# A change to a kernel

A Trainium2 kernel in raw Bass. Each change is traced through the code before it is run; then its result is given, and at the end why.

## The inputs

From the reference program:

~~~python
D_MODEL = 1024
BATCH = 1
SEQ = 256
DEPTH = 1
DEC_BATCH = 8
DEC_SEQ = 1
PAST_LEN = 2048
PAGE_SIZE = 128
D_CONV = D_MODEL
CONV_W = 3
D_SSM = D_MODEL
SSM_H = 16
SSM_GROUPS = D_SSM // SSM_H
STATE_N = 64
DT_MIN = 0.001
DT_MAX = 0.1
N_EXPERTS = 64
TOP_K = 8
N_ROUTE_GROUPS = 8
TOPK_GROUPS = 4
D_EXPERT = 256
D_SHARED = 256
ROUTED_SCALE = 2.5
LN_EPS = 1e-5
ALPHA = (2.0 * DEPTH) ** 0.25
BETA = (8.0 * DEPTH) ** -0.25
D_IN = 3 * D_CONV + D_SSM + 2 * D_MODEL
kernel_name = "hybrid_shortconv_s5_moe_decode_step"
F32 = jnp.float32
~~~

The reference program's inputs, by name, type and shape:

~~~text
x_prompt: float32 [1, 256, 1024]
x_sample: float32 [8, 1, 1024]
state_conv: float32 [1, 8, 2, 1024]
state_ssm_re: float32 [1, 8, 64, 64]
state_ssm_im: float32 [1, 8, 64, 64]
w_in: float32 [1, 1024, 6144]
b_in: float32 [1, 6144]
conv_w: float32 [1, 3, 1024]
w_conv_out: float32 [1, 1024, 1024]
a_re: float32 [1, 64, 64]
a_im: float32 [1, 64, 64]
log_dt: float32 [1, 64]
ssm_b_re: float32 [1, 64, 64, 16]
ssm_b_im: float32 [1, 64, 64, 16]
ssm_c_re: float32 [1, 64, 16, 64]
ssm_c_im: float32 [1, 64, 16, 64]
ssm_d: float32 [1, 1024]
w_glu: float32 [1, 1024, 1024]
b_glu: float32 [1, 1024]
w_ssm_out: float32 [1, 1024, 1024]
w_o: float32 [1, 1024, 1024]
ln1_g: float32 [1, 1024]
ln1_b: float32 [1, 1024]
w_router: float32 [1, 1024, 64]
router_bias: float32 [1, 64]
w_gate: float32 [1, 64, 1024, 256]
w_up: float32 [1, 64, 1024, 256]
w_down: float32 [1, 64, 256, 1024]
ws_gate: float32 [1, 1024, 256]
ws_up: float32 [1, 1024, 256]
ws_down: float32 [1, 256, 1024]
ln2_g: float32 [1, 1024]
ln2_b: float32 [1, 1024]
~~~

## The kernel

This version passes the check below. Parts that the changes do not touch are left out, as marked.

~~~python
from contextlib import ExitStack
import numpy as np
import concourse.bass as bass
from concourse import mybir
ALU = mybir.AluOpType
ACT = mybir.ActivationFunctionType
AX = mybir.AxisListType
F32 = mybir.dt.float32
I32 = mybir.dt.int32
BF16 = mybir.dt.bfloat16
P = 128
D = 1024
KC = D // P
LP = 256
NS = 8
T = LP + NS
G, H, N = 64, 16, 64
NT = G * N // P
# ... lines 19 to 24 left out
E = 64
F = 256
FC = F // P
TOPK, RG, TOPG = 8, 8, 4
# ... lines 29 to 31 left out
ALPHA = 2.0 ** 0.25
TC = 3
# ... lines 34 to 44 left out
V_BIN = 0
V_BGLU = V_BIN + 6 * KC
V_CW = V_BGLU + KC
V_D = V_CW + 3 * KC
V_LN = V_D + KC
# ... lines 50 to 53 left out
NV = V_RB + E
# ... lines 55 to 59 left out
class Steps:
    def __init__(self, eng, sem):
        self.eng, self.sem, self.n = eng, sem, 0
    def did(self, ins):
        ins.then_inc(self.sem, 1)
        self.n += 1
        return self.n
    def settle(self):
        self.eng.wait_ge(self.sem, self.n)
def build(nc, x_t, w_front, vecs, b_sm, c_sm, h0, conv_state, w_router, w_gu, w_dn,
          o_y, o_conv_p, o_conv_s, o_ssm_p, o_ssm_s):
    with ExitStack() as ctx:
        def sb(name, shape, dt=F32):
            return ctx.enter_context(nc.sbuf_tensor(name, shape, dt))
        def sem(name):
            return ctx.enter_context(nc.semaphore(name))
# ... lines 76 to 86 left out
        SLOTS = 4
# ... lines 88 to 93 left out
        SHARED_BANKS = (7, 4, 5, 1)
        TOTAL_BANK = 3
        LAST_BANKS = (3, 6, 1, 7, 0, 5, 4, 3)
        vec = sb("vec", [P, NV])
        ident = sb("ident", [P, P])
        ones = sb("ones", [P, P])
        tri = sb("tri", [P, P])
        tri16 = sb("tri16", [P, P], BF16)
        ones16 = sb("ones16", [P, P], BF16)
        mu = sb("mu", [P, 3, T])
        sml = sb("sml", [P, 24, NT])
        cst = sb("cst", [P, KC, 2, NS])
        rounds = sb("rounds", [P, 2], I32)
# ... lines 107 to 113 stand in the diff
        low = sb("low", [P, 6 * D])
        high = sb("high", [P, 2 * NT * T + 4096 + 2 * NT * SEG + NT * ROW + 2 * NT * 32 + 2 * NT * NS])
        b_in_sm, bb, bT = carve(low[:], (2, NT, 32), (2, NT, 32), (2, KC, P))
# ... lines 117 to 119 left out
            high[:], (2, NSEG, NT, ROW), (2, 4, UNIT * LP), (NT, SEG), (NT, SEG), (NT, ROW), (2, NT, 32), (2, NT, NS))
        x_rows, xg, dn_6, y_flat = carve(low[:], (D,), (KC, P), (FC, D), (2 * D,))
# ... lines 122 to 127 stand in the diff
        xrow = [y_flat[:, 0:D], y_flat[:, D:2 * D], y_rest]
        scores, rt = carve(xg.rearrange("p k s -> p (k s)"), (TC, E), (4, TC, E))
        top8, cmp, before, scores_t = carve(x_rows, (TC, RG, 8), (TC, RG, RG), (RG, RG), (2 * P,))
        gu_5, = carve(ring[:].rearrange("p s k m -> p (s k m)"), (KC, 2 * F))
        dn_4, = carve(bgb[:].rearrange("p k t -> p (k t)"), (FC, D))
        dn_5, = carve(us[:].rearrange("p k t -> p (k t)"), (FC, D))
        dn_7, = carve(xcb[:].rearrange("p k t -> p (k t)"), (FC, D))
        SLOT_PAIRS = ((4, 5), (0, 1), (2, 3))
        DOWN_PAIRS = ((4, 5), (0, 1), (2, 3), (7, 5), (0, 1), (2, 3))
        gu = [gu_ring[:, i] for i in range(SLOTS)] + [gu_4, gu_5]
        dn = [dn_ring[:, i] for i in range(SLOTS)] + [dn_4, dn_5, dn_6, dn_7]
        val_flat, pos, s_flat, iota, pk_flat, small, group, token_no, sw_flat = carve(
            xT[:].rearrange("p k t -> p (k t)"), (TC * E * 3,), (TC, E), (2 * TC * SL,), (2, SL), (TC * E // 2,), (64,), (3, TC, RG), (T,), (T,))
        val, = carve(val_flat.bitcast(BF16), (TC, E, 2, 3))
        S, = carve(s_flat.bitcast(BF16), (2, TC, 2 * SL))
        sw, = carve(sw_flat.bitcast(BF16), (2, T))
        pk, = carve(pk_flat.bitcast(BF16), (TC, E))
        wr_g = y_flat[:, D:D + KC * E].rearrange("p (k e) -> p k e", k=KC)
        HT = T - P
        logits_t = y_flat[:, D + KC * E:D + KC * E + HT]
# ... lines 148 to 161 stand in the diff
        s_vec, s_b, s_c, s_h0, s_cst = (sem(n) for n in ("vec_loaded", "b_loaded", "c_loaded", "h0_loaded", "cst_loaded"))
        slot_loaded = [sem(f"slot{i}_loaded") for i in range(RING)]
# ... lines 164 to 170 left out
        acc_ready = sem("acc_ready")
# ... lines 172 to 199 left out
        centered = sem("centered")
# ... lines 201 to 203 left out
        mean_parts = sem("first_mean_parts_ready")
        squares_summed = sem("first_squares_summed")
# ... lines 206 to 212 stand in the diff
        bias_out = sem("router_bias_out")
# ... lines 214 to 220 stand in the diff
        xrow_ready = sem("xrow_ready")
        rows_stored = sem("rows_stored")
# ... lines 223 to 227 left out
        shared_gu = sem("shared_gu")
        shared_mid = sem("shared_gu_first_halves")
        shared_silu = sem("shared_silu")
        shared_h = sem("shared_h")
# ... lines 232 to 242 left out
        xg_ready = sem("xg_ready")
# ... lines 244 to 268 left out
        y_ready = sem("y_ready")
        stored = sem("stored")
# ... lines 271 to 284 left out
        with nc.Block() as block:
            PER_TURN = 6
# ... lines 287 to 294 left out
            SHARED_AT = (None, (0, 1), (2,), (3,), (4,), (5,), (6, 7))
            @block.sync
            def _(sp):
                for i in range(X_PARTS):
# ... lines 299 to 301 left out
                    if i == 0:
                        sp.dma_start(vec[:], vecs).then_inc(s_vec, 16)
# ... lines 304 to 311 left out
                def load_gu(s, w, halves=range(2)):
                    for h in halves:
                        sp.dma_start(gu[s][:, HC * h:HC * h + HC], w[:, HC * 2 * F * h:HC * 2 * F * (h + 1)]).then_inc(gu_in[s][h], 16)
                parts = [("gu", 2, 0), ("dn", 2, 0), ("gu", 3, 1), ("dn", 3, 1), ("gu", 0, 4), ("dn", 4, 2), ("gu", 4, 2), ("dn", 5, 3), ("gu", E, 3), ("dn", E, 6)]
                pieces = [(kind, e, s, h) for kind, e, s in parts for h in range(2 if kind == "gu" else 1)]
                for n in range(RING, STRIPS):
# ... lines 318 to 321 left out
                    if n == CONV + RING:
                        sp.wait_ge(u_ready, 1)
                        sp.dma_start(o_conv_p, cgb[:, :, LP - 2:LP]).then_inc(conv_stored, 16)
                        sp.dma_start(o_conv_s[:, :, 0], cst[:, :, 1]).then_inc(conv_stored, 16)
                        sp.dma_start(o_conv_s[:, :, 1], cgb[:, :, LP:T]).then_inc(conv_stored, 16)
                    if n == GLU + 2:
                        sp.wait_ge(fin_ready, 4)
                        sp.dma_start(o_ssm_p, sml[:, 18:20]).then_inc(ssm_stored, 16)
                        sp.dma_start(o_ssm_s, h0s).then_inc(ssm_stored, 16)
                        sp.wait_ge(y_ready_ssm, KC)
                        sp.dma_start(wr, w_router).then_inc(router_loaded, 16)
                    if n > GLU + 2 and (len(pieces) > 1 or n == STRIPS - 1):
# ... lines 334 to 336 left out
                        if kind == "gu":
# ... lines 338 to 341 left out
                sp.wait_ge(weights_summed, KC)
                load_gu(5, w_gu[1])
# ... lines 344 to 350 stand in the diff
                    sp.dma_start(x_dram[c * P:c * P + tok[c]], xrow[c][0:tok[c]]).then_inc(rows_stored, 16)
                sp.wait_ge(shared_mid, 1)
                sp.wait_ge(gathered[0], 16)
                load_gu(3, w_gu[5], [0])
                sp.wait_ge(shared_gu, 2 * FC)
                load_gu(3, w_gu[5], [1])
                def refill(it, slots, downs, experts):
                    for h, through in enumerate((gu_mid, gu_done)):
                        sp.wait_ge(through, it + 1)
                        for s, e in zip(slots, experts):
                            sp.dma_start(gu[s][:, HC * h:HC * h + HC], w_gu[bass.ds(e, 1), :, HC * 2 * F * h:HC * 2 * F * (h + 1)].rearrange("o p f -> (o p) f")).then_inc(gu_in[s][h], 16)
                    sp.wait_ge(dn_done, it + 1)
                    for s, e in zip(downs, experts):
                        if s is not None:
# ... lines 365 to 369 left out
                with sp.Fori(0, refills) as q:
                    for k in range(5, 5 + PER_TURN):
# ... lines 372 to 378 stand in the diff
            @block.gpsimd
            def _(pool):
# ... lines 381 to 383 left out
                st.settle()
                pool.affine_select(out=ident[:], in_=ones[:], pattern=[[-1, P]], compare_op=ALU.is_equal,
# ... lines 386 to 391 stand in the diff
                    pool.wait_ge(demod_done, k + 1)
                    pool.tensor_tensor(prompt_part(0, k), half_prod(k, 0), half_prod(k, 1), ALU.add)
# ... lines 394 to 399 left out
                for k in range(KC):
                    pool.tensor_scalar(wr_g[:, k], wr[:, k], vec[:, V_LN + k:V_LN + k + 1], None, ALU.mult).then_inc(gained, 1)
                pool.wait_ge(glu_ready, 1)
                pool.memset(scores_t, 0.5).then_inc(scores_cleared, 1)
                pool.affine_select(out=before, in_=ones[:, 0:RG * RG].rearrange("p (g h) -> p g h", g=RG), pattern=[[1, RG], [-1, RG]],
                                   compare_op=ALU.is_gt, fill=0.0, base=0, channel_multiplier=0).then_inc(before_ready, 1)
                for k in range(1, POOL_SQUARES):
# ... lines 407 to 409 left out
                    pool.tensor_tensor(sq[:, 0], sq[:, 0], sq[:, k], ALU.add).then_inc(squares_summed, 1)
# ... lines 411 to 416 left out
                pool.iota(tokid, pattern=[[P, TC]], base=1, channel_multiplier=1, allow_small_or_imprecise_dtypes=True).then_inc(iotas_ready, 1)
# ... lines 418 to 422 left out
                pool.tensor_copy(val[:, :, :, 1, 0], tokid[:, 0:1].rearrange("p (c o) -> p c o", o=1).broadcast_to([P, TC, E])).then_inc(constants_ready, 1)
                pool.iota(token_no, pattern=[[1, T]], base=1, channel_multiplier=0, allow_small_or_imprecise_dtypes=True).then_inc(numbers_ready, 1)
                pool.wait_ge(rows_stored, 16 * TC)
                pool.wait_ge(gathers_cleared, 1)
                last_x = pool.to_reg(T - 1)
                def gather(u):
                    pool.sem_inc(rows_moved, 1)
# ... lines 430 to 448 left out
                pool.tensor_tensor(four_sums, acc[:, 0:HC], acc[:, HC:KC], ALU.add).then_inc(channels_summed, 1)
# ... lines 450 to 453 left out
                for k in range(1, POOL_SQUARES):
# ... lines 455 to 457 left out
                    pool.tensor_tensor(sq[:, 0], sq[:, 0], sq[:, k], ALU.add).then_inc(last_squares_summed, 1)
            @block.scalar
            def _(act):
                act.wait_ge(before_ready, 1)
                act.activation(tri16[:], tri[:], ACT.Copy).then_inc(tri_ready, 1)
                act.wait_ge(angles_ready, 1)
                act.activation(sml[:, 8:10], sml[:, 8:10], ACT.Sin).then_inc(sines_ready, 1)
                act.wait_ge(s_vec, 16)
                def projected(n, out, func):
                    act.wait_ge(strips_done, n + 1)
                    act.activation(out[:, n % KC], psum[:, 6 + n % 2, 0:T], func,
                                   bias=vec[:, V_BIN + n:V_BIN + n + 1]).then_inc(bank_free[n % 2], 1)
# ... lines 470 to 472 left out
                for r in range(2):
                    act.activation(bT[:, r].rearrange("p (a c) s -> p a (c s)", a=2), psum[:, 2 * r:2 * r + 2, :], ACT.Copy).then_inc(bt_ready, 1)
# ... lines 475 to 487 left out
                def gelu(c):
                    act.wait_ge(y_used, c + 1)
                    act.activation(us[:, c], us[:, c], ACT.Gelu_apprx_tanh).then_inc(z_ready, 1)
                for n in range(CONV - 1, GLU):
                    if n >= CONV:
                        act.wait_ge(strips_done, n + 1)
                        act.activation(bgb[:, n % KC], psum[:, 6 + n % 2, 0:T], ACT.Copy).then_inc(bank_free[n % 2], 1)
# ... lines 495 to 497 left out
                for n in range(GLU, SSM):
                    act.wait_ge(strips_done, n + 1)
                    act.activation(xcb[:, n % KC], psum[:, 6 + n % 2, 0:T], ACT.Sigmoid,
                                   bias=vec[:, V_BGLU + n % KC:V_BGLU + n % KC + 1]).then_inc(bank_free[n % 2], 1)
                def squares(nth, src):
                    if nth == 0:
                        act.activation(sml[0:1, 22, 0:1], ones[0:1, 0:1], ACT.Abs_reciprocal_sqrt)
# ... lines 505 to 541 stand in the diff
                        act.wait_ge(shared_h, FC)
                    else:
                        act.wait_ge(hx_ready, it)
                    act.activation(sil_sl, psum[:, GU_BANK, 0:F], ACT.Silu).then_inc(silu_done, 1)
                    act.wait_ge(h_turned, it + 1)
# ... lines 547 to 552 stand in the diff
                        act.wait_ge(last_dn, 2)
                        act.wait_ge(row_means, 1)
                        for q in range(QUARTERS):
                            cols = slice(D // QUARTERS * q, D // QUARTERS * (q + 1))
                            act.activation(y_rest[:, cols], psum[:, 4 + q // 2, D // QUARTERS * (q % 2):D // QUARTERS * (q % 2 + 1)], ACT.Identity,
                                           bias=row_bias, scale=gain[:, u]).then_inc(last_rows, 1)
# ... lines 559 to 561 left out
                    act.activation(y_terms[:, 0], psum[:, 4:6].rearrange("p b f -> p (b f)"), ACT.Copy, scale=gain[:, u]).then_inc(first_term, 1)
                    act.wait_ge(rest_ready, it + 1)
                    act.activation(y_terms[:, 1], y_rest, ACT.Copy).then_inc(second_term, 1)
                visit(0, 0, first=True)
                with act.Fori(0, turns) as q:
                    for k in range(1, 1 + PER_TURN):
                        visit(q * PER_TURN + k, k % 2)
                visit(turns * PER_TURN + 1, 1, last=True)
# ... lines 570 to 576 stand in the diff
                def do(ins):
                    st.did(ins)
                    st.settle()
                V = vec
                a_re, a_im, ldt = (V[:, c:c + NT] for c in (V_ARE, V_AIM, V_LDT))
                S_ = [sml[:, i] for i in range(24)]
# ... lines 583 to 595 left out
                dve.wait_ge(s_vec, 16)
# ... lines 597 to 608 left out
                dve.sem_inc(angles_ready, 1)
# ... lines 610 to 674 left out
                def turned_back(c, r):
                    for j in range(2):
# ... lines 677 to 679 left out
                        nth = 4 * c + 2 * r + j
# ... lines 681 to 684 left out
                        dve.wait_ge(bx_ready, nth + 1)
# ... lines 686 to 713 left out
                dve.sem_inc(scanned, 1)
# ... lines 715 to 741 left out
                def convolution():
# ... lines 743 to 746 left out
                    dve.sem_inc(u_ready, 1)
# ... lines 748 to 763 left out
                    dve.sem_inc(v_ready, 1)
# ... lines 765 to 780 left out
                for n in range(GLU, SSM):
                    dve.wait_ge(bank_free[n % 2], n // 2 + 1)
                    dve.tensor_tensor(cgb[:, n % KC], us[:, n % KC], xcb[:, n % KC], ALU.mult).then_inc(glu_ready, 1)
# ... lines 784 to 789 left out
                def residual(n):
                    dve.wait_ge(strips_done, n + 1)
                    dve.scalar_tensor_tensor(xcb[:, n % KC], xT[:, n % KC], ALPHA, psum[:, 6 + n % 2, 0:T], ALU.mult, ALU.add).then_inc(bank_free[n % 2], 1)
# ... lines 793 to 801 left out
                for n in range(OUT, STRIPS - 1):
# ... lines 803 to 811 left out
                    if n + 2 == STRIPS - 1:
                        sum_inputs(3, KC)
                        dve.sem_inc(mean_parts, 1)
                for b in range(2):
                    dve.wait_ge(bank_free[b], STRIPS // 2 - b)
                def center(nth, src, n):
                    dve.wait_ge(stat_out, 2 * nth + 1)
                    dve.scalar_tensor_tensor(src[:, n], psum[:, MEAN_BANK[nth], 0:T], -1.0 / D, src[:, n], ALU.mult, ALU.add).then_inc(centered, 1)
                def deviation(nth):
                    dve.wait_ge(centered, KC * (nth + 1))
                    dve.wait_ge(stat_out, 2 * nth + 2)
                    do(dve.tensor_scalar(mu[:, 0], psum[:, SQUARE_BANK[nth], 0:T], 1.0 / D, EPS, ALU.mult, ALU.add))
                    dve.sem_inc(var_ready, 1)
                    dve.wait_ge(std_ready, nth + 1)
                    do(dve.scalar_tensor_tensor(mu[:, 2], mu[:, 1], -0.5, mu[:, 0], ALU.mult, ALU.mult))
                    do(dve.tensor_tensor(mu[:, 2], mu[:, 2], mu[:, 1], ALU.mult))
                    do(dve.scalar_tensor_tensor(mu[:, 0], mu[:, 2], 1.5, mu[:, 1], ALU.add, ALU.mult))
                biased, masked, left, picked = (rt[:, i] for i in range(4))
                gs, rank, cnt = (group[:, i] for i in range(3))
                total, cm, over = small[:, 30:33], small[:, 33:34], small[:, 34:38]
                dve.wait_ge(stat_out, 1)
# ... lines 833 to 849 stand in the diff
                do(dve.tensor_tensor(biased, scores_in, rb, ALU.add))
                for c in range(TC):
                    for g in range(RG):
                        st.did(dve.max(top8[:, c, g], biased[:, c, g * EG:g * EG + EG]))
                st.settle()
                dve.wait_ge(before_ready, 2)
                do(dve.tensor_tensor(gs, top8[:, :, :, 0], top8[:, :, :, 1], ALU.add))
                me = gs.rearrange("p c (g o) -> p c g o", o=1).broadcast_to([P, TC, RG, RG])
                other = gs.rearrange("p c (o g) -> p c o g", o=1).broadcast_to([P, TC, RG, RG])
                earlier = before.rearrange("p (o g) h -> p o g h", o=1).broadcast_to([P, TC, RG, RG])
# ... lines 860 to 875 left out
                dve.wait_ge(constants_ready, 3 + TC)
# ... lines 877 to 879 left out
                dve.sem_inc(picks_ready, 1)
# ... lines 881 to 884 left out
                def select(u, pair, nth):
                    p2 = pos[:, :, bass.ds(pair * 2, 2)]
                    dve.tensor_tensor(S[:, u].rearrange("p c (j s) -> p c j s", j=2),
                                      iota[:, u].rearrange("p (c j s) -> p c j s", c=1, j=1).broadcast_to([P, TC, 2, SL]),
                                      p2.rearrange("p c (j s) -> p c j s", s=1).broadcast_to([P, TC, 2, SL]), ALU.is_equal).then_inc(select_ready, 1)
                    dve.wait_ge(select_ready, nth)
# ... lines 891 to 917 left out
                dve.sem_inc(lists_ready, 1)
# ... lines 919 to 921 left out
                do(dve.tensor_tensor(wts, wts, total.rearrange("p (c o) -> p c o", o=1).broadcast_to([P, TC, E]), ALU.mult))
# ... lines 923 to 926 left out
                dve.sem_inc(weights_ready, 1)
                for u in range(2):
                    dve.wait_ge(weights_out, u + 1)
# ... lines 930 to 939 stand in the diff
                def add(n, first, bank):
                    dve.wait_ge(combined, first + (n + 1))
                    dve.tensor_tensor(acc[:, n], acc[:, n], psum[:, bank, 0:T], ALU.add).then_inc(added, 1)
                def visit(it, u, before=None, last=False):
# ... lines 944 to 953 left out
                    if last:
                        dve.wait_ge(channels_summed, 3)
                        dve.wait_ge(rows_read, 1)
                        do(dve.tensor_tensor(gain_sum, row_sum[:, 0], gain[:, 1 - u], ALU.mult))
# ... lines 958 to 963 stand in the diff
                            add(n, before, SUM_BANKS[n % SUMS])
                    dve.wait_ge(silu_done, it + 1)
                    dve.tensor_tensor(h_sl, sil_sl, psum[:, GU_BANK, F:2 * F], ALU.mult).then_inc(hx_ready, 1)
                    if before is not None:
                        for n in range(SUMS, KC):
                            add(n, before, SUM_BANKS[n % SUMS])
# ... lines 970 to 983 left out
                dve.wait_ge(acc_ready, KC)
                dve.sem_inc(added, 1)
                with dve.Fori(0, turns) as q:
                    for k in range(1, 1 + PER_TURN):
                        visit(q * PER_TURN + k, k % 2, before=q * (PER_TURN * KC) + KC * (k - 1))
                visit(turns * PER_TURN + 1, 1, before=turns * (PER_TURN * KC), last=True)
# ... lines 990 to 992 left out
                for n in range(KC):
                    dve.scalar_tensor_tensor(acc[:, n], psum[:, MEAN_BANK[1], 0:T], -1.0 / D, acc[:, n], ALU.mult, ALU.add).then_inc(sum_centered, 1)
# ... lines 995 to 998 left out
                for n in range(KC):
                    dve.wait_ge(sum_centered, n + 1)
                    dve.wait_ge(combined, last + (n + 1))
# ... lines 1002 to 1008 stand in the diff
                    if n >= 2:
                        pe.wait_ge(slot_loaded[n % RING], strip_count(n))
                        pe.wait_ge(bank_free[n % 2], n // 2)
                    for k in range(KC):
                        if rhs_ready is not None:
# ... lines 1014 to 1021 left out
                        if between is not None:
                            between(k)
                def state_inputs(c, r):
                    nth = 4 * c + 2 * r
                    if r == 0:
                        pe.wait_ge(bank_free[c % 2], c // 2 + 1)
                    if nth > 1:
                        pe.wait_ge(bx_used, nth - 1)
                    for i in range(PB):
                        rows = slice(32 * i, 32 * i + 32)
# ... lines 1032 to 1043 left out
                def keep_warm(n, bank):
                    for _ in range(n):
                        pe.matmul(psum[:, bank, 0:P], ident[:], ident[:], start=True, stop=True)
# ... lines 1047 to 1057 left out
                for n in range(CG, GLU):
# ... lines 1059 to 1065 left out
                    strip(n, xT if n < CONV else xcb, between=inputs_between if X_FROM <= n < X_FROM + KC else None)
# ... lines 1067 to 1070 left out
                for n in range(GLU, SSM):
                    strip(n, us, rhs_ready=z_ready if n == GLU else None)
                for n in range(SSM, OUT):
                    strip(n, cgb, rhs_ready=glu_ready if n == SSM else None)
                for n in range(OUT, STRIPS):
                    if n == STRIPS - 1:
                        pe.wait_ge(mean_parts, 1)
                        pe.matmul(psum[:, MEAN_BANK[0], 0:T], ones[:], mu[:, 2], start=True, stop=True).then_inc(stat_out, 1)
                    strip(n, bgb, rhs_ready=m_ready if n == OUT else None)
                def logits(first, end):
# ... lines 1081 to 1087 stand in the diff
                    pe.matmul(psum[:, SQUARE_BANK[0], 0:T], ones[:], sq[:, k], start=(k == POOL_SQUARES), stop=False)
                pe.wait_ge(squares_summed, POOL_SQUARES - 1)
                pe.matmul(psum[:, SQUARE_BANK[0], 0:T], ones[:], sq[:, 0], start=False, stop=True).then_inc(stat_out, 1)
                pe.wait_ge(gained, KC)
                logits(0, KC).then_inc(logits_ready, 1)
# ... lines 1093 to 1099 stand in the diff
                    for c, (half, at) in enumerate(((0, 0), (1, 0), (1, P))):
                        rows = slice(E * half, E * half + E)
                        ins = pe.transpose(scores_in[:, c], scores_t[rows, at:at + P], ident[rows, rows])
# ... lines 1103 to 1130 stand in the diff
                for c in range(TC + 1):
                    for b in range(min(c + 1, TC)):
                        ins = pe.matmul(psum[:, 6, c * E:c * E + E] if c < TC else psum[:, TOTAL_BANK, 0:E], tri16[:] if b == c else ones16[:], pk[:, b], start=(b == 0), stop=(b == min(c, TC - 1)))
                ins.then_inc(counted, 1)
                def select_part(u, q, out):
                    for c in range(TC):
                        ins = pe.matmul(psum[:, 6, 0:6], S[:, u, c], val[:, c, u * 2:u * 2 + 2, q], start=(c == 0), stop=(c == TC - 1))
                    ins.then_inc(out, 1)
                def select(u, pair):
                    for c in range(TC):
                        ins = pe.matmul(psum[:, 6, 0:12], S[:, u, c], val[:, c, bass.ds(pair * 2, 2)].rearrange("p e q v -> p (e q v)"), start=(c == 0), stop=(c == TC - 1))
                    ins.then_inc(selected, 1)
                def turn():
                    for k in range(KC):
                        ins = pe.transpose(psum[:, 2 + k // 4, (k % 4) * P:(k % 4) * P + P], x_rows[:, k * P:k * P + P], ident[:])
# ... lines 1146 to 1149 left out
                pe.wait_ge(xrow_ready, TC)
                shared_in(3, 0, HC).then_inc(shared_mid, 1)
# ... lines 1152 to 1169 left out
                def shared_down(n, bank):
                    for f in range(FC):
                        ins = pe.matmul(psum[:, bank, 0:T], dn[6][:, f, n * P:n * P + P], hT[:, f], start=(f == 0), stop=False)
                    return ins
                def combine(u, first, shared):
                    for n in range(KC):
                        if n >= SUMS:
                            pe.wait_ge(added, first + (n - SUMS + 2))
                        if n in shared:
                            pe.wait_ge(dn_in[6], 16)
# ... lines 1180 to 1187 stand in the diff
                            ins = pe.matmul(psum[SL * j:SL * j + SL, GU_BANK, :], xg[:, k, SL * j:SL * j + SL], gu[slots[j]][:, k],
                                            start=(k == 0), stop=(k == KC - 1))
# ... lines 1190 to 1192 left out
                    if before is not None:
                        pe.wait_ge(y_split, it)
                        pe.wait_ge(sw_ready, it)
                        if gathers is None:
                            pe.wait_ge(rows_read, 1)
                        combine(1 - u, before, shared)
                    pe.wait_ge(hx_ready, it + 1)
                    for f in range(FC):
                        ins = pe.transpose(psum[:, GU_BANK, f * P:f * P + P], h_sl[:, f * P:f * P + P], ident[:])
# ... lines 1202 to 1209 left out
                    if before is None:
                        pe.wait_ge(shared_h, FC)
# ... lines 1212 to 1217 left out
                    if before is not None:
                        pe.wait_ge(added, before + (KC + 1))
# ... lines 1220 to 1228 left out
                def turn_of_pairs(q, shared):
                    for k in range(1, 1 + PER_TURN):
                        visit(q * PER_TURN + k, k % 2, SLOT_PAIRS[k % 3], DOWN_PAIRS[k % 6], q * 32 + (16 * (k // 3) + 16), q * 16 + (16 if k == 3 else 32),
                              before=q * (PER_TURN * KC) + KC * (k - 1), gathers=q * 48 + 16 * ((k + 1) // 2 + 1), shared=SHARED_AT[k] if shared else ())
# ... lines 1233 to 1240 left out
                for n in range(KC):
                    pe.wait_ge(last_rows, QUARTERS if LAST_BANKS[n] in (4, 5) else 1 + n // 2)
                    if LAST_BANKS[n] in LAST_BANKS[:n]:
                        pe.wait_ge(centered, KC + LAST_BANKS.index(LAST_BANKS[n]) + 1)
# ... lines 1245 to 1249 left out
                pe.matmul(psum[:, SQUARE_BANK[1], 0:T], ones[:], sq[:, 0], start=False, stop=True).then_inc(stat_out, 1)
# ... lines 1251 to 1322 left out
~~~

## The check

Each version is built for the chip and then run in the instruction-level simulator with its race detector on. The run must end, and the outputs must be finite and agree with the reference within bounds. A version can fail by a data race, a semaphore race, a deadlock, NaN or inf, wrong values, a read of memory that it has not written, or a refusal by the build. The simulator fills memory that was never written with NaN and refuses most reads of bytes that still belong to an earlier tile. The race detector takes semaphore waits and drains, with what follows from them, as order. Queue order serves between TensorE's matmuls and transposes, except in the row-tile case below; on another engine it does not order a compute instruction's write after an earlier compute instruction's read, whatever the distance. It also counts as data races, when nothing orders them, two engines on one PSUM bank and 32-partition quadrant, reads included; two matmuls from different row tiles of one tiling mode into one bank and quadrant; and two Pool instructions in which different Q7 cores both read or both write the same 16 partitions, the cores being counted from each operand's start partition. A wait on an engine's compute instruction covers its earlier compute instructions. Most reads of SBUF or PSUM bytes last written under another tensor's name are refused, padding included.

## Change 1, to the kernel above

~~~diff
--- before.py
+++ after.py
@@ -107,7 +107,8 @@
         idx = sb("idx", [P, 2], mybir.dt.uint32)
         xT = sb("xT", [P, KC, T])
         us = sb("us", [P, KC, T])
-        cgb = sb("cgb", [P, KC, T])
+        cgb_wide = sb("cgb", [P, KC, T + 1])
+        cgb = cgb_wide[:, :, 0:T]
         xcb = sb("xcb", [P, KC, T])
         bgb = sb("bgb", [P, KC, T])
         ring = sb("ring", [P, RING, KC, P])
@@ -122,6 +123,8 @@
         y_terms, = carve(y_flat.bitcast(BF16)[:, 0:3 * D], (3, D))
         _, hT = carve(sml[:].rearrange("p a t -> p (a t)"), (64,), (FC, T))
         sil, wts = carve(mu[:].rearrange("p a t -> p (a t)"), (FC, T), (TC, E))
+        gates = (mu[:, 1], y_flat[:, 0:T])
+        dev = mu[:, 0]
         hT_sl, h_sl, sil_sl = carve(mu[:].rearrange("p a t -> p (a t)"), (FC, 2 * SL), (F,), (F,))
         gu_ring, dn_ring, y_rest, _, gu_4 = carve(high[:], (SLOTS, KC, 2 * F), (SLOTS, FC, D), (D,), (64,), (KC, 2 * F))
         wr = y_rest[:, 0:KC * E].rearrange("p (k e) -> p k e", k=KC)
@@ -148,14 +151,19 @@
         sw_last, channel_sum, both_sums = carve(xT[:].rearrange("p k t -> p (k t)"), (T,), (T,), (T,))
         four_sums, two_sums = carve(gu_4.rearrange("p k f -> p (k f)"), (HC, T), (2, T))
         meta, dest, gain, row_sum, gain_sum, mean_gain, row_bias = carve(sml[:].rearrange("p a t -> p (a t)"), (2, 2), (2, 1), (2, 1), (2, 1), (1,), (1,), (1,))
-        r_, x1, sq = xcb[:], cgb[:], us[:]
-        acc = x1
+        r_, weighted, sq = xcb[:], cgb, us[:]
+        acc = weighted
         POOL_SQUARES = 4
+        LOGIT_BANK, BIAS_BANK, COLUMN_BANK = 4, 7, 6
+        DVE_WEIGHTED = 4
         strip_sums, weight_sum = (sml[:].rearrange("p a t -> p (a t)")[:, a:b] for a, b in ((0, KC * KC), (2 * NT, 2 * NT + KC)))
         tok = [P, P, NS]
         x_dram = nc.dram_tensor("x_rows_dram", [T, D], F32, kind="Internal").ap()
         tokid = small[:, 0:TC]
         router_bias = sml[:, 23, 0:1]
+        shared_shift = sml[:, 23, 1:1 + 2 * FC]
+        dev_column = sml[:, 23, 5:5 + TC]
+        acc_shift = sml[:, 23, 8:8 + KC]
         psum = ctx.enter_context(nc.psum_tensor("banks", [P, 8, 512], F32))
         X_BANKS = (psum[:, 0:2], psum[:, 2:4], psum[:, 4:6])
         scores_in = psum[:].rearrange("p b f -> p (b f)")[:, 6 * 512 - E:6 * 512 - E + TC * E].rearrange("p (c e) -> p c e", c=TC)
@@ -206,7 +214,13 @@
         constants_ready = sem("router_constants_ready")
         var_ready = sem("var_ready")
         std_ready = sem("std_ready")
-        x1_ready = sem("x1_ready")
+        shift_column = sem("shift_column_ready")
+        weighted_dve = sem("rows_weighted_by_dve")
+        weighted_act = sem("rows_weighted_by_act")
+        dev_ready = sem("first_deviation_ready")
+        columns_out = sem("deviation_columns_out")
+        columns_ready = sem("deviation_columns_ready")
+        gates_scaled = sem("shared_gates_scaled")
         logits_ready = sem("logits_ready")
         scores_ready = sem("scores_ready")
         gained = sem("router_gained")
@@ -214,7 +228,7 @@
         bias_ready = sem("router_bias_ready")
         logits_scaled = sem("logits_scaled")
         scores_turned = sem("scores_turned")
-        x1_scaled = sem("x1_scaled")
+        acc_scaled = sem("acc_scaled")
         y_scaled = sem("y_scaled")
         router_loaded = sem("router_loaded")
         xrow_turned = sem("xrow_turned")
@@ -344,7 +358,9 @@
                 sp.dma_start(dn[4], w_dn[0]).then_inc(dn_in[4], 16)
                 sp.wait_ge(stat_out, 2)
                 sp.dma_start(dn[5], w_dn[1]).then_inc(dn_in[5], 16)
-                sp.wait_ge(x1_scaled, KC)
+                sp.wait_ge(logits_ready, 1)
+                sp.wait_ge(weighted_dve, DVE_WEIGHTED)
+                sp.wait_ge(weighted_act, KC - DVE_WEIGHTED)
                 sp.dma_start(dn[7], w_dn[6]).then_inc(dn_in[7], 16)
                 for c in range(TC):
                     sp.wait_ge(xrow_ready, c + 1)
@@ -372,7 +388,7 @@
                         refill(q * PER_TURN + k, SLOT_PAIRS[k % 3], DOWN_PAIRS[(k + 3) % 6], [(q * (2 * PER_TURN) + (2 * k + 6 + j)) % E for j in range(2)])
                 for h in range(KC // 2):
                     sp.wait_ge(y_ready, 2 * h + 2)
-                    sp.dma_start(o_y[:, 2 * h:2 * h + 2], x1[:, 2 * h:2 * h + 2]).then_inc(stored, 16)
+                    sp.dma_start(o_y[:, 2 * h:2 * h + 2], acc[:, 2 * h:2 * h + 2]).then_inc(stored, 16)
                 sp.wait_ge(conv_stored, 16 * 3)
                 sp.wait_ge(ssm_stored, 16 * 2)
                 sp.wait_ge(stored, 16 * (KC // 2))
@@ -386,6 +402,8 @@
                                    fill=0.0, base=0, channel_multiplier=1).then_inc(ident_ready, 1)
                 pool.affine_select(out=tri[:], in_=ones[:], pattern=[[1, P]], compare_op=ALU.is_gt,
                                    fill=0.0, base=0, channel_multiplier=-1).then_inc(before_ready, 1)
+                pool.wait_ge(s_vec, 16)
+                pool.tensor_copy(cgb_wide[:, :, T], vec[:, V_LN + KC:V_LN + 2 * KC]).then_inc(shift_column, 1)
                 pool.wait_ge(s_c, 16)
                 pool.tensor_scalar(cS[:, 1], cS[:, 1], -1.0, None, ALU.mult).then_inc(negc_ready, 1)
                 for k in range(UNITS):
@@ -505,37 +523,40 @@
                     for n in range(KC):
                         act.wait_ge(centered, nth * KC + n + 1)
                         act.activation(sq[:, n], src[:, n], ACT.Square).then_inc(squared, 1)
+                    if nth == 0:
+                        for n in range(DVE_WEIGHTED, KC):
+                            act.activation(weighted[:, n], src[:, n], ACT.Copy, scale=vec[:, V_LN + n:V_LN + n + 1]).then_inc(weighted_act, 1)
                     act.wait_ge(var_ready, nth + 1)
                     act.activation(mu[:, 1], mu[:, 0], ACT.Abs_reciprocal_sqrt).then_inc(std_ready, 1)
                 squares(0, r_)
                 act.activation(sml[0:1, 22, 0:1], ones[0:1, 0:1], ACT.Sigmoid)
                 act.wait_ge(bias_out, 1)
-                act.activation(router_bias, psum[:, 1, 0:1], ACT.Copy).then_inc(bias_ready, 1)
+                act.activation(router_bias, psum[:, BIAS_BANK, 0:1], ACT.Copy).then_inc(bias_ready, 1)
                 act.wait_ge(scores_cleared, 1)
                 act.wait_ge(bias_ready, 1)
                 act.wait_ge(logits_scaled, 2)
                 act.activation(scores_t[:, 0:HT], logits_t, ACT.Sigmoid, bias=router_bias).then_inc(scores_ready, 1)
-                for n in range(KC):
-                    act.wait_ge(x1_scaled, n + 1)
-                    act.activation(x1[:, n], x1[:, n], ACT.Identity, bias=vec[:, V_LN + KC + n:V_LN + KC + n + 1]).then_inc(x1_ready, 1)
+                act.wait_ge(columns_out, 1)
+                for c in range(TC):
+                    act.activation(dev_column[0:tok[c], c:c + 1], psum[0:tok[c], COLUMN_BANK, 256 + c:257 + c], ACT.Copy).then_inc(columns_ready, 1)
+                act.wait_ge(columns_ready, TC)
                 for c in range(TC):
                     act.wait_ge(xrow_turned, c + 1)
-                    act.activation(xrow[c][0:tok[c]], psum[0:tok[c], 2 * (c % 2):2 * (c % 2) + 2].rearrange("p b f -> p (b f)"), ACT.Copy).then_inc(xrow_ready, 1)
+                    act.activation(xrow[c][0:tok[c]], psum[0:tok[c], 2 * (c % 2):2 * (c % 2) + 2].rearrange("p b f -> p (b f)"), ACT.Copy,
+                                   scale=dev_column[0:tok[c], c:c + 1]).then_inc(xrow_ready, 1)
+                act.activation(acc_shift, vec[:, V_LN + KC:V_LN + 2 * KC], ACT.Copy, scale=ALPHA)
                 act.wait_ge(picks_ready, 1)
                 act.activation(x_rows.rearrange("p (k m) -> p k m", m=P), ones[:].rearrange("p (o m) -> p o m", o=1).broadcast_to([P, KC, P]),
                                ACT.Copy, scale=0.0).then_inc(gathers_cleared, 1)
                 turns = n_turns(act)
                 def rows_in(it):
                     act.wait_ge(turned, it)
-                    act.activation(xg.rearrange("p (b k) s -> p b (k s)", b=2), psum[:, 2:4], ACT.Copy).then_inc(xg_ready, 1)
+                    for k in range(KC):
+                        act.activation(xg[:, k], psum[:, 2 + k // 4, (k % 4) * P:(k % 4) * P + P], ACT.Identity, bias=vec[:, V_LN + KC + k:V_LN + KC + k + 1]).then_inc(xg_ready, 1)
                 rows_in(1)
                 for f in range(FC):
-                    act.wait_ge(shared_gu, f + 1)
-                    act.activation(sil[:, f], psum[:, SHARED_BANKS[f], 0:T], ACT.Silu).then_inc(shared_silu, 1)
-                act.wait_ge(shared_gu, 2 * FC)
-                act.wait_ge(x1_ready, KC)
-                for n in range(KC):
-                    act.activation(acc[:, n], x1[:, n], ACT.Copy, scale=ALPHA).then_inc(acc_ready, 1)
+                    act.wait_ge(gates_scaled, f + 1)
+                    act.activation(gates[f], gates[f], ACT.Silu, bias=shared_shift[:, f:f + 1]).then_inc(shared_silu, 1)
                 def visit(it, u, first=False, last=False):
                     act.wait_ge(gu_done, it + 1)
                     if first:
@@ -547,6 +568,10 @@
                     act.activation(hT_sl.rearrange("p f s -> p (f s)"), psum[:, GU_BANK, 0:FC * 2 * SL], ACT.Copy).then_inc(hT_ready, 1)
                     if not last:
                         rows_in(it + 2)
+                    if first:
+                        for n in range(KC):
+                            act.wait_ge(acc_scaled, n + 1)
+                            act.activation(acc[:, n], acc[:, n], ACT.Identity, bias=acc_shift[:, n:n + 1]).then_inc(acc_ready, 1)
                     if last:
                         act.wait_ge(gain_ready, it + 1)
                         act.activation(sml[0:1, 22, 0:1], ones[0:1, 0:1], ACT.Abs_reciprocal_sqrt)
@@ -570,7 +595,7 @@
                 squares(1, acc)
                 for n in range(KC):
                     act.wait_ge(y_scaled, n + 1)
-                    act.activation(x1[:, n], x1[:, n], ACT.Identity, bias=vec[:, V_LN + 3 * KC + n:V_LN + 3 * KC + n + 1]).then_inc(y_ready, 1)
+                    act.activation(acc[:, n], acc[:, n], ACT.Identity, bias=vec[:, V_LN + 3 * KC + n:V_LN + 3 * KC + n + 1]).then_inc(y_ready, 1)
             @block.vector
             def _(dve):
                 st = Steps(dve, dve_own)
@@ -833,17 +858,22 @@
                 do(dve.scalar_tensor_tensor(mu[:, 1], xT[:, KC - 1], -ALPHA * D, psum[:, MEAN_BANK[0], 0:T], ALU.mult, ALU.add))
                 for n in range(KC - 1):
                     center(0, r_, n)
+                def weight_rows(first, end):
+                    for n in range(first, end):
+                        dve.wait_ge(centered, n + 1)
+                        dve.tensor_scalar(weighted[:, n], r_[:, n], vec[:, V_LN + n:V_LN + n + 1], None, ALU.mult).then_inc(weighted_dve, 1)
+                weight_rows(0, 2)
                 dve.wait_ge(strips_done, STRIPS)
                 dve.scalar_tensor_tensor(r_[:, KC - 1], mu[:, 1], -1.0 / D, psum[:, 6 + (STRIPS - 1) % 2, 0:T], ALU.mult, ALU.add).then_inc(centered, 1)
                 dve.wait_ge(centered, KC)
                 dve.sem_inc(bank_free[(STRIPS - 1) % 2], 1)
+                weight_rows(2, DVE_WEIGHTED)
                 deviation(0)
+                dve.sem_inc(dev_ready, 1)
                 dve.wait_ge(logits_ready, 1)
                 for half, tokens in enumerate((slice(0, HT), slice(P, T))):
                     rows = slice(E * half, E * half + E)
-                    dve.tensor_tensor(logits_t[rows], psum[rows, 0, 0:HT], mu[rows, 0, tokens], ALU.mult).then_inc(logits_scaled, 1)
-                for n in range(KC):
-                    dve.scalar_tensor_tensor(x1[:, n], r_[:, n], vec[:, V_LN + n:V_LN + n + 1], mu[:, 0], ALU.mult, ALU.mult).then_inc(x1_scaled, 1)
+                    dve.tensor_tensor(logits_t[rows], psum[rows, LOGIT_BANK, 0:HT], dev[rows, tokens], ALU.mult).then_inc(logits_scaled, 1)
                 dve.wait_ge(scores_turned, 1)
                 rb = vec[:, V_RB:V_RB + E].rearrange("p (o e) -> p o e", o=1).broadcast_to([P, TC, E])
                 st.did(dve.tensor_copy(scores, scores_in))
@@ -930,10 +960,21 @@
                     for j in range(2):
                         h = slice(SL * j, SL * j + SL)
                         dve.tensor_reduce(meta[h, u, 0:1], psum[h, 6, 3 * j:3 * j + 3], AX.X, ALU.add).then_inc(weights_read, 1)
+                def scale_shared(f, out):
+                    dve.wait_ge(shared_gu, f + 1)
+                    st.did(dve.tensor_copy(shared_shift[:, f:f + 1], psum[:, SHARED_BANKS[f], T:T + 1]))
+                    st.did(dve.tensor_tensor(out, psum[:, SHARED_BANKS[f], 0:T], dev, ALU.mult))
+                dve.wait_ge(rows_stored, 16 * TC)
+                for f in range(FC):
+                    scale_shared(f, gates[f])
+                st.settle()
+                dve.sem_inc(gates_scaled, FC)
+                for f in range(FC):
+                    scale_shared(FC + f, hT[:, f])
+                st.settle()
                 for f in range(FC):
                     dve.wait_ge(shared_silu, f + 1)
-                    dve.wait_ge(shared_gu, FC + f + 1)
-                    dve.tensor_tensor(hT[:, f], sil[:, f], psum[:, SHARED_BANKS[FC + f], 0:T], ALU.mult).then_inc(shared_h, 1)
+                    dve.scalar_tensor_tensor(hT[:, f], hT[:, f], shared_shift[:, FC + f:FC + f + 1], gates[f], ALU.add, ALU.mult).then_inc(shared_h, 1)
                 turns = n_turns(dve)
                 dve.wait_ge(numbers_ready, 1)
                 dve.wait_ge(weights_read, 4)
@@ -958,6 +999,9 @@
                         dve.scalar_tensor_tensor(both_sums, sw[:, 1 - u], gain_sum, channel_sum, ALU.mult, ALU.add).then_inc(rows_summed, 1)
                         dve.wait_ge(gain_ready, it + 1)
                         do(dve.tensor_scalar(mean_gain, gain[:, u], -1.0 / D, None, ALU.mult))
+                    if before is None:
+                        for n in range(KC):
+                            dve.scalar_tensor_tensor(acc[:, n], weighted[:, n], ALPHA, dev, ALU.mult, ALU.mult).then_inc(acc_scaled, 1)
                     if before is not None:
                         dve.wait_ge(added, before + 1)
                         for n in range(SUMS):
@@ -1002,7 +1046,7 @@
                     dve.tensor_tensor(acc[:, n], acc[:, n], psum[:, LAST_BANKS[n], 0:T], ALU.add).then_inc(centered, 1)
                 deviation(1)
                 for n in range(KC):
-                    dve.scalar_tensor_tensor(x1[:, n], acc[:, n], vec[:, V_LN + 2 * KC + n:V_LN + 2 * KC + n + 1], mu[:, 0], ALU.mult, ALU.mult).then_inc(y_scaled, 1)
+                    dve.scalar_tensor_tensor(acc[:, n], acc[:, n], vec[:, V_LN + 2 * KC + n:V_LN + 2 * KC + n + 1], mu[:, 0], ALU.mult, ALU.mult).then_inc(y_scaled, 1)
             @block.tensor
             def _(pe):
                 def strip(n, rhs, rhs_ready=None, between=None):
@@ -1081,7 +1125,7 @@
                     for k in range(first, end):
                         pe.wait_ge(centered, k + 1)
                         for half, tokens in enumerate((slice(0, HT), slice(P, T))):
-                            ins = pe.matmul(psum[E * half:E * half + E, 0, 0:HT], wr_g[:, k], r_[:, k, tokens], start=(k == 0), stop=(k == KC - 1))
+                            ins = pe.matmul(psum[E * half:E * half + E, LOGIT_BANK, 0:HT], wr_g[:, k], r_[:, k, tokens], start=(k == 0), stop=(k == KC - 1))
                     return ins
                 for k in range(POOL_SQUARES, KC):
                     pe.wait_ge(squared, k + 1)
@@ -1093,7 +1137,7 @@
                 pe.wait_ge(router_loaded, 16)
                 for k in range(KC):
                     for half in range(2):
-                        ins = pe.matmul(psum[E * half:E * half + E, 1, 0:1], wr[:, k], vec[:, V_LN + KC + k:V_LN + KC + k + 1], start=(k == 0), stop=(k == KC - 1))
+                        ins = pe.matmul(psum[E * half:E * half + E, BIAS_BANK, 0:1], wr[:, k], vec[:, V_LN + KC + k:V_LN + KC + k + 1], start=(k == 0), stop=(k == KC - 1))
                 ins.then_inc(bias_out, 1)
                 def turn_scores():
                     pe.wait_ge(scores_ready, 1)
@@ -1103,28 +1147,32 @@
                     ins.then_inc(scores_turned, 1)
                 def shared_in(f, first, end):
                     for k in range(first, end):
-                        ins = pe.matmul(psum[:, SHARED_BANKS[f], 0:T], gu[3][:, k, f * P:f * P + P], x1[:, k], start=(k == 0), stop=(k == KC - 1))
+                        ins = pe.matmul(psum[:, SHARED_BANKS[f], 0:T + 1], gu[3][:, k, f * P:f * P + P], cgb_wide[:, k], start=(k == 0), stop=(k == KC - 1))
                     if end == KC:
                         ins.then_inc(shared_gu, 1)
                     return ins
                 def turn_x1(c, k):
-                    return pe.transpose(psum[0:tok[c], 2 * (c % 2) + k // 4, (k % 4) * P:(k % 4) * P + P], x1[:, k, c * P:c * P + tok[c]], ident[:])
-                keep_warm(6, 2)
+                    return pe.transpose(psum[0:tok[c], 2 * (c % 2) + k // 4, (k % 4) * P:(k % 4) * P + P], weighted[:, k, c * P:c * P + tok[c]], ident[:])
+                def turn_block(c):
+                    for k in range(KC):
+                        ins = turn_x1(c, k)
+                    ins.then_inc(xrow_turned, 1)
+                pe.wait_ge(weighted_dve, DVE_WEIGHTED)
+                pe.wait_ge(weighted_act, KC - DVE_WEIGHTED)
+                turn_block(0)
+                pe.wait_ge(dev_ready, 1)
+                for c in range(TC):
+                    ins = pe.matmul(psum[0:tok[c], COLUMN_BANK, 256 + c:257 + c], dev[:, c * P:c * P + tok[c]], ident[:, 0:1], start=True, stop=True)
+                ins.then_inc(columns_out, 1)
                 turn_scores()
+                turn_block(1)
                 for h in range(2):
                     pe.wait_ge(gu_in[3][h], 16)
-                for k in range(KC):
-                    pe.wait_ge(x1_ready, k + 1)
-                    for c in range(2):
-                        ins = turn_x1(c, k)
-                        if k == KC - 1:
-                            ins.then_inc(xrow_turned, 1)
-                    shared_in(0, k, k + 1)
+                pe.wait_ge(shift_column, 1)
+                shared_in(0, 0, KC)
+                pe.wait_ge(xrow_ready, 1)
+                turn_block(2)
                 shared_in(1, 0, HC)
-                pe.wait_ge(xrow_ready, 1)
-                for k in range(KC):
-                    ins = turn_x1(2, k)
-                ins.then_inc(xrow_turned, 1)
                 pe.wait_ge(tri_ready, 1)
                 pe.wait_ge(picks_ready, 1)
                 pe.wait_ge(xrow_ready, 2)
@@ -1180,8 +1228,11 @@
                             shared_down(n, SUM_BANKS[n % SUMS])
                         combine_chunk(n, u, SUM_BANKS[n % SUMS], shared=(n in shared))
                 def visit(it, u, slots, downs, loaded, first_down=None, before=None, gathers=None, shared=()):
-                    pe.wait_ge(xg_ready, it + 1)
+                    if before is not None:
+                        pe.wait_ge(xg_ready, it * KC + KC)
                     for k in range(KC):
+                        if before is None:
+                            pe.wait_ge(xg_ready, k + 1)
                         for j in range(2):
                             if k % HC == 0:
                                 pe.wait_ge(gu_in[slots[j]][k // HC], loaded + (16 if slots[j] == 3 else 0))
~~~

### Trace

1. Hunks in order.
- `cgb` becomes `cgb_wide` [P, 8, 265] with `cgb` as its first 264 columns.
- `gates` = `mu[:, 1]` and `y_flat[:, 0:T]`; `dev` = `mu[:, 0]`.
- `weighted` and `acc` alias `cgb`. LOGIT/BIAS/COLUMN banks are 4/7/6. Small columns are placed in `sml[:, 23]`.
- New semaphores: shift_column, weighted_dve, weighted_act, dev_ready, columns_out, columns_ready, gates_scaled, acc_scaled.
- Sync: the dn[7] load waits on logits_ready and the weighted counts; the o_y source is renamed.
- Pool: copies the LN shift into column T.
- Scalar: weights rows 4..7, copies the deviation columns out of bank 6, scales xrow, adds the shift in `rows_in` (8 increments), applies Silu in place, shifts `acc` in visit 0.
- Vector: weights rows 0..3, reads logits from bank 4, scales the shared products, scales `acc` in visit 0.
- Tensor: matmuls with 265 columns, three `turn_block`s, three column matmuls into bank 6, new xg_ready counts.

2. Column T. Pool writes `cgb_wide[:, :, T]` after s_vec. Readers are the `shared_in` matmuls, behind `pe.wait_ge(shift_column, 1)`. N = 265 fp32 fits a 512-column bank. Both sides of the copy are [P, 8]. Written before read.

3. Weighted rows. DVE writes rows 0,1 after centered 1,2, and rows 2,3 after centered 8. ACT writes rows 4..7 after waiting up to centered 8. Were the PE's reads of the old `cgb` over? Those are strips SSM..OUT-1; each centered row of `r_` depends on the later OUT strips, so the matmuls have finished. PE waits for 4 and 4 before `turn_block(0)`. Closed.

4. Logits and bias banks. Strips alternate between banks 6 and 7. With STRIPS//2 waited on both and the last residual centered (centered 8) before the logits finish, bank 7 is free for the bias matmul. `logits(0, KC)` waits for each centered row. Bank 4's prior users are in lines not printed; MEAN_BANK and SQUARE_BANK values are also left out, so nothing is claimed there.

5. Deviation columns. PE writes `psum[0:tok[c], COLUMN_BANK, 256 + c:257 + c]`: lhsT `dev[:, c*P...]` is [128, tok], rhs is `ident[:, 0:1]`, giving dev[0, t] in partition t. Shapes are legal: 128, 128, 8 output partitions. PE waits for dev_ready 1, raised after the settled `deviation(0)`. Values are right.

6. Who else uses bank 6 at that time? `scores_in` starts at flat column 6*512 - 64 = 3008 and runs 192 columns to 3200. Bank 6 begins at 3072. So scores_in[:, 0] lies in bank 5 (448..511), and scores_in[:, 1], scores_in[:, 2] lie in bank 6, columns 0..127. The column outputs at 256..258 share no bytes with them, but share the bank and all four quadrants.

7. PE order: three column matmuls, `ins.then_inc(columns_out, 1)`, then `turn_scores()`, which does `pe.wait_ge(scores_ready, 1)` and transposes into scores_in c = 0, 1, 2. ACT order: the Sigmoid raises scores_ready, then `act.wait_ge(columns_out, 1)`, then three Copy activations reading bank 6, raising columns_ready. Does PE wait for columns_ready before its bank 6 transposes? The only waiter printed is `act.wait_ge(columns_ready, TC)`. Does ACT wait for scores_turned before its reads? No. PE's scores_ready wait covers ACT only up to the Sigmoid; the copies come after it. Thus ACT reads of bank 6 (quadrants 0..3 for c = 0) and PE writes of scores_in[:, 1] in the same bank have no order either way. Both are released by the same moment: the Sigmoid done and columns_out at 1. The Trainium skill's PSUM page says any two different engines on one bank and quadrant at once raise `PSUM_COLLISION`, even on disjoint columns. This is a conflict.

8. A second conflict follows from the same reads: DVE, after scores_turned 1, does `dve.tensor_copy(scores, scores_in)`, reading bank 6. It is not ordered after the ACT copies, since scores_turned comes from a PE that never waited for them.

9. xrow. xrow[1] overlays `wr_g` and `logits_t`. ACT writes it after xrow_turned 2; `turn_block(1)` follows `turn_scores`, which saw scores_ready, and PE's logits matmuls precede it. xrow[2] overlays `wr`, last read by the bias matmuls earlier on PE and by Pool before gained 8. `turn_block(2)` reuses banks 0 and 1 after xrow_ready 1. Closed by those waits.

10. Shared gates. DVE waits for rows_stored 48 before writing `y_flat[:, 0:T]`, so xrow[0] has been stored. Values: gate = product*dev, Silu with bias shift; up = product*dev + shift, times gate. `st.settle()` precedes `sem_inc(gates_scaled, FC)`, and ACT asks for 1 and 2, both met by one jump to 2. Consistent.

11. Does `dev` survive until visit 0? The `mu` carve gives hT_sl 0..255, h_sl 256..511, sil_sl 512..767 (2*SL = 128, as the 128-partition uses show). `dev` is 0..263. In visit 0, DVE reads `dev` in eight `scalar_tensor_tensor(acc[:, n], weighted[:, n], ALPHA, dev, ...)`, then `dve.wait_ge(silu_done, it + 1)`, then writes h_sl, which hits `dev` columns 256..263. silu_done comes from ACT, which waited for gu_done and shared_h, both independent of acc_scaled. acc_scaled is waited on only by ACT, later. This write after an earlier read on the vector queue has nothing but queue order, which the check does not count. By contrast gates[0] (264..527) is safe: ACT waited for shared_h before silu_done.

12. hT_sl written by ACT over `dev`: it waits for h_turned, behind hx_ready, whose DVE instruction follows the acc reads, and a wait covers earlier instructions. Fine.

13. Counts. `rows_in` adds 8 per call. Visit 0 asks for 1..8; visit it asks for 8*it + 8. `acc_ready` still reaches 8, and `dve.wait_ge(acc_ready, KC)` comes after visit 0, where ACT now raises it; acc_scaled precedes the h_sl write on DVE, so there is no cycle. Was `acc` still being read by PE when scaled? DVE had waited for shared_gu 4, which follows all `turn_block`s. Closed.

14. Weighing. The bank 6 conflict (step 7) comes first and is unordered on every schedule: PE transposes against ACT column copies. The `dev`/h_sl overlap (step 11) is a second, later race. Values and counts otherwise look right and no deadlock appears. The race detector is expected to report a data race.

Verdict before the run: it fails with a data race (chance of passing: 4 in 100).

### Result

The version failed with a data race.

~~~text
PsumBankConflict: PSUM bank conflict (core 0): Activation READ(banks) and the earlier PE WRITE(banks) both use PSUM bank 6, partitions 0-31, and nothing orders them: the earlier instruction is PE instruction #845 and engine Activation is only synchronized with PE instructions through #842.
Prior Instruction I-3919 :  PE Matmult out=[dt.float32@banks_set+3136:[[4096, 128], [1, 64]]] in=[dt.float32@ident_set+8256:[[128, 64], [1, 64]], dt.float32@low_set+393792:[[6144, 64], [1, 128]]] start_tensor_calc=True stop_tensor_calc=True is_transpose=True tile_size=(64, 128) tile_position=(64, 0)  update:S[scores_turned]++1
Current Instruction I-980 : ACT Activation wait:S[deviation_columns_out]>=1 out=[dt.float32@sml_set+741:[[768, 128], [1, 1]]] in=[dt.float32@banks_set+3328:[[4096, 128], [1, 1]], 0, 1, 0] func=ActivationFunctionType.Copy  update:S[deviation_columns_ready]++1
~~~

## Trying a fix

Steps 7 and 8 already found this fault: the message sets the Activation read at `banks_set+3328`, the first deviation column, against PE instruction #845, the scores transpose at `+3136`, both in bank 6, partitions 0-31. A repair must hold PE for `columns_ready`. The write found in step 11 needs a wait on `acc_scaled`.

~~~diff
--- before.py
+++ after.py
@@ -1003,4 +1003,5 @@
                         for n in range(KC):
                             dve.scalar_tensor_tensor(acc[:, n], weighted[:, n], ALPHA, dev, ALU.mult, ALU.mult).then_inc(acc_scaled, 1)
+                        dve.wait_ge(acc_scaled, KC)
                     if before is not None:
                         dve.wait_ge(added, before + 1)
@@ -1165,4 +1166,5 @@
                     ins = pe.matmul(psum[0:tok[c], COLUMN_BANK, 256 + c:257 + c], dev[:, c * P:c * P + tok[c]], ident[:, 0:1], start=True, stop=True)
                 ins.then_inc(columns_out, 1)
+                pe.wait_ge(columns_ready, TC)
                 turn_scores()
                 turn_block(1)
~~~

The three copies end before any transpose enters bank 6, and the vector read behind `scores_turned` inherits that order. The copies need only `columns_out` and the Sigmoid, which wait for nothing later on PE, so no cycle appears. The eight reads of `dev` end before `h_sl` is written; that wait needs only earlier vector work. The main risk is a further fault in left-out lines, such as another user of the small columns or of a moved bank. Chance of passing: 77 in 100.

The patched version passed the check.

The run confirms that nothing reported remains in the simulator; no chip ran the patched version. `pe.wait_ge(columns_ready, TC)` cures the bank conflict. It gives up the overlap of ACT's copies with the scores transposes, the first block's in bank 5 included; a wait after that block's transpose would also do. Nor is holding PE the only repair, as "must" has it: ACT's reads could instead be ordered after both the transposes and the vector read of `scores_in`; not run. Everything in the change stays. No run tested the wait on `acc_scaled` alone, so its need is unproven.

## Why change 1 failed

The deciding rule is that two engines may not use one PSUM bank and quadrant without order, even at disjoint columns. It stands in the check and on the Trainium skill's PSUM page. That page measured errors and wrong reads, so overlap harms a chip; not run. In the earlier passing kernel `turn_scores` had no ACT column read beside it in bank 6.

The trace in hindsight. Step 7, with the addresses of step 6, decided it, and both hold: 3008 + 192 = 3200, so two blocks fall in bank 6. One detail of step 4 is false: it says `STRIPS//2` is waited on both banks, but `dve.wait_ge(bank_free[b], STRIPS // 2 - b)` asks for one less on bank 7. Its conclusion stands, since the last residual's read is covered by centered 8, which `logits(0, KC)` waits for before the bias matmuls.

Step 8's conflict closes with the same wait, because `scores_turned` now comes after ACT's copies. Step 11's overlap of `h_sl` with `dev` columns 256 to 263 is closed in the patched version by `dve.wait_ge(acc_scaled, KC)`; no message names it, so that it would have been reported is likely, not run. Step 4 left the bank constants open because their lines are not printed; the pass shows no reported conflict there.

To carry over. When a change puts a small PSUM result into a bank, compute which banks every flat-addressed view spans, and find the waits that order its write and its read against every access by another engine to that bank and quadrant, reads included; either order will do. When a carved buffer gains a later reader, check the next write over it on the same engine too.
